# A change to a kernel

A Trainium2 kernel in raw Bass. Each change is traced through the code before it is run; then its result is given, and at the end why.

## The inputs

From the reference program:

~~~python
D_MODEL = 1024
BATCH = 1
SEQ = 512
DEPTH = 2
N_MIXERS = 2
PLE_DIM = 256
CONV_DIM = D_MODEL
CONV_WIDTH = 31
HEAD_DIM = 64
HEADS_PER_GROUP = 8
DILATION_GROUPS = ((128, 1), (512, 4), (2048, 16))
N_GROUPS = len(DILATION_GROUPS)
QKV_DIM = N_GROUPS * HEADS_PER_GROUP * HEAD_DIM
ATTN_OUT_DIM = HEADS_PER_GROUP * HEAD_DIM
BLOCK = 128
ROPE_THETA = 500000.0
ROT_DIM = HEAD_DIM // 4
EPS = 1e-6
NEG_INF = -1e30
N_CONV_LAYERS = (DEPTH + 1) // 2
N_ATTN_LAYERS = DEPTH // 2
OUT_SCALE = (2.0 * DEPTH) ** -0.5
PLE_SCALE = 0.5
DEPTH_2 = 1
CHUNK = 64
ATT_HEADS = 8
ATT_KV_HEADS = 2
ATT_HEAD_DIM = 64
IDX_HEADS = 8
IDX_HEAD_DIM = 64
TOPK_MAX = 256
Q_BLOCK = 128
MLSTM_HEADS = 4
MLSTM_QK_DIM = 64
MLSTM_V_DIM = 128
CONV_WIDTH_2 = 4
MIX_A = ATT_HEADS * ATT_HEAD_DIM
MIX_B = MLSTM_HEADS * MLSTM_V_DIM
D_FF = 2816
D_IN = sum(SPLIT_WIDTHS)
_drawn_inputs = setup_inputs
def setup_inputs(seed=0):
    out = dict(first_inputs(seed))
    for name, value in second_inputs(seed + 1).items():
        if name != "x":
            out[name + "_2"] = value
    return out
def setup_inputs(seed=0):
    import zlib
    import numpy as np
    out = dict(_drawn_inputs(seed))
    spreads = {}
    factors = {'norm_g': 7.191,
     'conv_dw_b': 5.406,
     'conv_ln_g': 8.0,
     'conv_ln_b': 8.0,
     'attn_q_norm': 8.0,
     'attn_k_norm': 8.0,
     'ple_norm_g': 33.731,
     'ffn1_norm_2': 5.276,
     'mix_norm_2': 3.849,
     'q_norm_2': 94.389,
     'k_norm_2': 92.637,
     'idx_k_norm_2': 112.232,
     'conv_b_2': 28.871,
     'b_i_2': 200.0,
     'b_f_2': 39.472,
     'm_head_norm_2': 64.0,
     'ffn2_norm_2': 23.702}
    for name, (base, spread) in spreads.items():
        noise = np.random.default_rng([zlib.crc32(name.encode()), seed]).standard_normal(out[name].shape)
        drawn = base * np.exp(spread * noise) if base else spread * noise
        out[name] = __import__('jax').numpy.asarray(drawn.astype(out[name].dtype))
    for name, factor in factors.items():
        out[name] = (out[name] * factor).astype(out[name].dtype)
    return out
~~~

## The kernel

This version passes the check below. Parts that the changes do not touch are left out, as marked.

~~~python
from collections import defaultdict
from contextlib import ExitStack, contextmanager
import numpy as np
import concourse.bass as bass
from concourse import mybir
P = 128
S = 512
D = 1024
KC = D // P
RING = 4
AHEAD = 3
EPS = 1e-6
NEG = -1e30
TAKEN = -3e38
CONV_W = 31
D_FF = 2816
FF = D_FF // P
HEAD = 64
# ... lines 19 to 43 left out
READS = (8, 8, 8, 8, 40, 4, 8, FF, 8, 28, 16, 4, 8, FF, 8)
TILES = (32, 4, 8, 8, 40, 4, 8, 2 * FF, 24, 28, 16, 4, 8, 2 * FF, 24)
TILES0 = [sum(TILES[:n]) for n in range(15)]
READ0 = [4 + sum(READS[:n]) for n in range(15)]
# ... lines 48 to 59 left out
class Counts:
    def __init__(self):
        self.n, self.rate, self.i = defaultdict(int), {}, None
    def at(self, sem, off=0):
        v = self.n.get(sem, 0) + off
        if self.i is not None and self.rate.get(sem, 0):
            if v <= 0 and not isinstance(sem, str):
                raise ValueError(f"a wait in a loop against {v}: {sem.name}")
            return self.i * self.rate[sem] + v
        return v
    def up(self, sem, by=1):
        self.n[sem] = self.n.get(sem, 0) + by
        return self.at(sem)
    @contextmanager
    def repeat(self, eng, times, rates):
        before = dict(self.n)
        self.rate = rates
        with eng.Fori(0, times) as i:
            self.i = i
            yield i
        self.i = None
        made = {s: v - before.get(s, 0) for s, v in self.n.items() if v != before.get(s, 0)}
        if made != {s: r for s, r in rates.items() if r}:
            raise ValueError("rates: " + str({(s if isinstance(s, str) else s.name): r for s, r in made.items()}))
        for s, r in made.items():
            self.n[s] = before.get(s, 0) + r * times
SLOTS = 10
QK_TILES = (0, 1, 3, 4, 5, 6)
V_TILES = (2, 7, 8)
SUM_SLOT = {t + 1: n for n, t in enumerate(QK_TILES)}
V_SLOT = {t + 1: g for g, t in enumerate(V_TILES)}
# ... lines 91 to 101 left out
FILL_NO = {u: n for n, u in enumerate(FILL)}
# ... lines 103 to 105 left out
BAND = [(HALF_BAND * b, min(HALF_BAND * b + HEAD, P)) for b in range(NQ)] + [(0, P)] * 2
BAND_AT = [HEAD * b for b in range(NQ)] + [NQ * HEAD, NQ * HEAD + P]
PT_COLUMNS = NQ * HEAD + 2 * P
TIMES = {"chunk": 4 * len(QK_TILES), "unit": 4 * UNITS, "step": 4 * (UNITS + 1)}
def build(nc, weights, x_in, ple_in, pos_in, params_in, consts_in, masks_in, out, spill):
    ctx = ExitStack()
    with ctx:
        def sb(name, shape, dt=F32):
            return ctx.enter_context(nc.sbuf_tensor(name, shape, dt))
        def sem(name):
            return ctx.enter_context(nc.semaphore(name))
        sb("edge", [P, LINE - LINE // 4])
        X = sb("X", [P, KC, S])
# ... lines 119 to 121 left out
        H_hi, H_lo = scope(("H_hi", [P, KC, S], F32R), ("H_lo", [P, KC, S], F32R))
        yb_hi, yb_lo, ds_P, ds_PT, ds_acc = scope(
            ("yb_hi", [P, 4, S], F32R), ("yb_lo", [P, 4, S], F32R), ("ds_P", [P, 2, S], F32), ("ds_PT", [P, 2, S], F32),
            ("ds_acc", [P, 9 * P], F32))
# ... lines 126 to 132 stand in the diff
        tmp = sb("tmp", [P, 2, S])
        var = sb("var", [P, S])
        r0 = sb("r0", [P, S])
        rs = sb("rs", [P, S])
        rx = sb("rx", [P, S])
# ... lines 138 to 145 left out
        with ExitStack() as s_first:
# ... lines 147 to 158 left out
            (at_raw, at_pair, at_near, at_far, at_T, at_SG, at_Sm, at_PT, at_Yh, at_Yl, at_V, at_st) = scope(
                ("at_raw", [P, 12, S], F32), ("at_pair", [P, 2, S], F32), ("at_near", [P, 4, S], F32), ("at_far", [P, 2 * P], F32),
# ... lines 161 to 163 left out
        mid_hi, mid_lo = scope(("mid_hi", [P, FF, S], F32R), ("mid_lo", [P, FF, S], F32R))
        m_hi, m_lo = scope(("m_hi", [P, KC, S], F32R), ("m_lo", [P, KC, S], F32R))
        with ExitStack() as s_mix:
# ... lines 167 to 173 left out
            with ExitStack() as s_ml:
                ml_U, ml_k, ml_m, ml_h, ml_EB, ml_cT = [s_ml.enter_context(nc.sbuf_tensor(n, sh, F32)) for n, sh in (
                    ("ml_U", [P, 12, S]), ("ml_k", [HEAD, MH, S]), ("ml_m", [HEAD, S]), ("ml_h", [P, S]),
# ... lines 177 to 182 left out
        landed = [sem(f"landed{i}") for i in range(RING)]
        x_loaded = [sem(f"x_loaded{q}") for q in range(4)]
        par_loaded, late_loaded, con_loaded, ple_loaded, mask_loaded, pos_loaded = (sem(n) for n in (
            "par_loaded", "late_loaded", "con_loaded", "ple_loaded", "mask_loaded", "pos_loaded"))
# ... lines 187 to 193 stand in the diff
        act_chain = sem("act_chain")
        dve_chain = sem("dve_chain")
        gated = sem("gated")
        sq_done = sem("sq_done")
# ... lines 198 to 217 left out
        pair_loaded = [sem(f"pair_loaded{i}") for i in range(2)]
        n_done = sem("n_done")
# ... lines 220 to 251 left out
        def begin(k, stage):
            k.n[tile_done], k.n[read_out] = TILES0[stage], READ0[stage]
        def stage_end(eng, own, k, stage):
# ... lines 255 to 261 stand in the diff
                return
            eng.drain().then_inc(ended[own], 1)
            k.up(ended[own])
            for other in ended:
                if other != own:
                    eng.wait_ge(ended[other], k.up(ended[other]))
        def unit_home(a, u):
            if a == 3 and u % 3 == 2:
                return at_raw[:, 0:2, :].rearrange("p a s -> p (a s)")[:, 0:768]
            return at_Sm[:, (u % 3 if a == 3 else u % 2), :]
        def unit_rows(u):
            return slice(HEAD * (u % 2), HEAD * (u % 2) + HEAD), u // 2
# ... lines 274 to 306 left out
        def attention_over(k, chunk=(), unit=(), step=()):
            for kind, sems in (("chunk", chunk), ("unit", unit), ("step", step)):
                for s in sems:
                    k.n[s] = k.n.get(s, 0) + TIMES[kind]
# ... lines 311 to 321 left out
        def _(sp):
            for u in range(RING):
                sp.dma_start(w_raw[:, u, :], weights[u]).then_inc(landed[u], 16)
            for q in range(2):
                sp.dma_start(pl_raw[:, 2 * q:2 * q + 2, :], ple_in[q]).then_inc(ple_loaded, 16)
            sp.dma_start(par[:, PARAMS["w_mq"]:NPARAM], params_in[:, PARAMS["w_mq"]:NPARAM]).then_inc(late_loaded, 16)
# ... lines 328 to 337 stand in the diff
                sp.dma_start(out[:, m:m + 1, :], X[:, m:m + 1, :]).then_inc(stored, 16)
# ... lines 339 to 356 stand in the diff
            k.up(x_summed)
            def link(instr):
                instr.then_inc(act_chain, 1)
                act.wait_ge(act_chain, k.up(act_chain))
            def copy(out_ap, in_ap):
                return act.activation(out_ap, in_ap, ACT.Copy)
            def prep():
                n = k.n.get("prep", 0)
                s = n % RING
# ... lines 366 to 372 stand in the diff
            def square(src):
                n = k.n.get(sq_done, 0)
                if n >= 2:
                    act.wait_ge(sq_used, k.at(sq_done, -1))
# ... lines 377 to 380 left out
            def guess(bank, scale, made=None, times=1):
                made = x_totalled if made is None else made
                act.wait_ge(made, k.up(made, times))
                if k.n.get(r0_done, 0):
                    act.wait_ge(rs_done, k.at(r0_done))
                link(act.activation(r0[:, :], ps[:, bank, :], ACT.Ln, bias=col("eps"), scale=scale))
                act.activation(r0[:, :], r0[:, :], ACT.Exp, scale=-0.5).then_inc(r0_done, 1)
                k.up(r0_done)
            def guess_var():
                act.wait_ge(var_done, k.up(var_done))
                link(act.activation(r0[:, :], var[:, :], ACT.Ln))
                act.activation(r0[:, :], r0[:, :], ACT.Exp, scale=-0.5).then_inc(r0_done, 1)
                k.up(r0_done)
            def square_x(m, n=1):
                act.wait_ge(x_summed, k.at(x_summed))
                if k.n.get(r0_done, 0):
# ... lines 397 to 401 left out
            def new_x(m, n, hi, gain, made):
                act.wait_ge(made, k.up(made))
                if hi is not None:
                    for j in range(m, m + n):
                        act.activation(hi[:, j, :], X[:, j, :], ACT.Copy, scale=col(gain, j)).then_inc(split_hi, 1)
                        k.up(split_hi)
                square_x(m, n)
            def split(dst, src_slot=None, src=None):
                act.wait_ge(tmp_done, k.up(tmp_done))
                copy(dst, tmp[:, src_slot, :] if src is None else src).then_inc(split_hi, 1)
                k.up(split_hi)
            def norm():
                logs()
                guess(4, 1.0 / D)
                for c in range(KC):
                    split(H_hi[:, c, :], c % 2)
            def ple(hi, gain):
                prep()
                logs()
                guess(4, 1.0 / D)
# ... lines 422 to 439 left out
            def ffn_up():
                logs()
                guess(4, 1.0 / D)
                with k.repeat(act, FF // 2, {scaled: 2, tmp_done: 2, gated: 2, split_hi: 2, **prep_rates(4)}) as i:
                    for j in range(2):
# ... lines 445 to 450 left out
                        copy(chunk(mid_hi, 2 * i + j), tmp[:, j:j + 1, :]).then_inc(split_hi, 1)
# ... lines 452 to 474 left out
            copy(pl_hi[:, :, :], pl_raw[:, :, :]).then_inc(act_out, 1)
            k.up(act_out)
            k.up(dve_out)
            def conv_gate(c):
                act.wait_ge(tile_done, CONV_DONE["s", c])
# ... lines 480 to 482 left out
            for c in range(KC):
                prep()
                act.wait_ge(read_out, k.up(read_out))
                copy(cv_yh[:, c % 2, PAD:PAD + S], cv_a[:, c % 2, :]).then_inc(y_hi, 1)
# ... lines 487 to 489 left out
                for n, t in enumerate(DVE_TAPS[c][0:2]):
                    act.activation(cv_acc[:, n, t:S], cv_a[:, c % 2, 0:S - t], ACT.Copy if n else ACT.Identity,
                                   bias=0.0 if n else col("taps", 32 * c + CONV_W),
                                   scale=col("taps", 32 * c + CONV_W - 1 - t)).then_inc(taps_begun, 1)
# ... lines 494 to 498 left out
                act.wait_ge(tile_done, CONV_DONE["g", c])
# ... lines 500 to 507 left out
            def projected(t):
                act.wait_ge(tile_done, k.up(tile_done))
                for q in range(2):
# ... lines 511 to 513 left out
                    copy(dst, src).then_inc(read_out, 1)
# ... lines 515 to 524 left out
            for c in range(KC):
                act.wait_ge(n_done, k.up(n_done))
# ... lines 527 to 566 left out
            for c in range(5):
                a = c - 1
                for j in range(SLOTS):
# ... lines 570 to 574 left out
                    for step in ((1, 2) if c == 4 else (2, 1)):
                        if a < 0 or not 0 <= j - step < UNITS:
                            continue
                        if step == 2:
# ... lines 579 to 585 left out
                            copy(at_PT[:, u % 2, NQ * HEAD:PT_COLUMNS], turned[:, S:S + 2 * P]).then_inc(pt_done, 1)
# ... lines 587 to 594 left out
                    if v is not None:
                        pair = c if j else a
                        act.wait_ge(v_turned, GROUPS * pair + v + 1)
                        copy(at_V[:, 3 * (pair % 2) + v, :], ps[:, 1, :]).then_inc(v_copied, 1)
# ... lines 599 to 603 left out
                    if c < 4:
# ... lines 605 to 613 left out
                        else:
                            act.wait_ge(tile_done, k.at(tile_done))
                            raw = at_raw[:, 6 * (c % 2) + QK_TILES.index(j), :]
                            copy(raw, ps[:, slot_bank(j), :]).then_inc(read_out, 1)
# ... lines 618 to 656 left out
            for t in range(13):
                if t == 2:
                    act.wait_ge(small_turned, 1)
                    act.activation(IW[:, :, 0:8], ps[:, 4, :].rearrange("p (b r) -> p b r", r=P)[:, :, 0:8],
                                   ACT.Copy, scale=(HEAD ** -0.5) * (8 ** -0.5)).then_inc(small_copied, 1)
# ... lines 662 to 672 left out
                if t == 10:
                    act.wait_ge(small_turned, 2)
                    copy(ml_cT[:, :, 0:4], ps[:, 4, 0:16].rearrange("p (b h) -> p b h", h=4)).then_inc(small_copied, 1)
                if t == 12:
                    act.wait_ge(v_turned, V0 + 1)
                    copy(ml_U[:, 4, :], ps[:, 5, :]).then_inc(v_copied, 1)
# ... lines 679 to 688 left out
                if t >= RAW_TILES:
# ... lines 690 to 693 left out
                    act.wait_ge(tile_done, k.up(tile_done))
                    copy(first_out(t), ps[:, bank_of(TILES0[9] + t), :]).then_inc(read_out, 1)
                    k.up(read_out)
                if 0 <= t - 4 < MH:
# ... lines 698 to 700 left out
                    copy(ml_k[:, h, :], ps[HEAD:P, 7, :]).then_inc(qk_copied, 1)
# ... lines 702 to 709 left out
            for s_ in range(15):
# ... lines 711 to 713 left out
                if s_ == 10:
                    act.wait_ge(v_turned, V0 + MH + 1)
                    copy(ds_kvi[:, 2, :], ps[:, 7, :]).then_inc(v_copied, 1)
                if s_ < 3:
                    act.wait_ge(v_turned, V0 + s_ + 2)
                    copy(ml_U[:, 5 + s_, :], ps[:, 5 if s_ == 0 else 7, :]).then_inc(v_copied, 1)
# ... lines 720 to 745 left out
                if s_ < len(MIX_TILES):
                    act.wait_ge(tile_done, k.up(tile_done))
# ... lines 748 to 765 left out
            for u in range(32):
# ... lines 767 to 770 left out
                copy(ds_PT[:, u % 2, 0:n], ps[:, 6 + u % 2, 0:n]).then_inc(pt_done, 1)
# ... lines 772 to 774 left out
                if u in FILL:
                    prep()
                    k.up(tile_done)
# ... lines 778 to 780 left out
                if u - 1 in FILL and FILL[u - 1][0] != "pb":
                    kind, n = FILL[u - 1]
                    act.wait_ge(tile_done, TILES0[10] + FILL_NO[u - 1] + 1)
                    copy(mb[:, n, :] if kind == "gb" else gate_a(n), ps[:, FILL_NO[u - 1] % 2, :]).then_inc(read_out, 1)
# ... lines 785 to 802 left out
            for m in range(4):
                prep()
                act.wait_ge(tmp_done, k.up(tmp_done))
                copy(m_hi[:, 2 * m:2 * m + 2, :], mb[:, 2 * m:2 * m + 2, :]).then_inc(split_hi, 1)
# ... lines 807 to 820 left out
        def _(dve):
            k = Counts()
            k.up(x_summed)
            def link(instr):
# ... lines 825 to 838 stand in the diff
                link(dve.tensor_scalar(var[:, :], ps[:, bank, :], scale, EPS, ALU.mult, ALU.add))
                refine(to)
            def refine(to):
                link(dve.tensor_tensor(to[:, :], r0[:, :], r0[:, :], ALU.mult))
                link(dve.scalar_tensor_tensor(to[:, :], to[:, :], -0.5, var[:, :], ALU.mult, ALU.mult))
                dve.scalar_tensor_tensor(to[:, :], to[:, :], 1.5, r0[:, :], ALU.add, ALU.mult).then_inc(rs_done, 1)
                dve.wait_ge(rs_done, k.up(rs_done))
            def head_var(bank):
                dve.wait_ge(sq_used, k.up(sq_used))
                dve.scalar_tensor_tensor(var[:, :], ps[:, bank, :], 1.0 / HEAD, ex[:, :], ALU.mult, ALU.add)\
# ... lines 849 to 853 left out
            def sum_x(n=1):
                dve.wait_ge(x_squared, k.up(x_squared))
                for j in range(n):
                    src = r0[:, :] if n == 1 else sq[:, j, :]
                    instr = dve.tensor_tensor(var[:, :], var[:, :], src, ALU.add)
# ... lines 859 to 862 left out
            def split_x(m, n, hi, lo, gain):
                if hi is not None:
                    for j in range(m, m + n):
                        dve.wait_ge(split_hi, k.up(split_hi))
                        dve.scalar_tensor_tensor(lo[:, j, :], X[:, j, :], col(gain, j), hi[:, j, :].bitcast(F32),
                                                 ALU.mult, ALU.subtract).then_inc(split_lo, 1)
                        k.up(split_lo)
                sum_x(n)
            def add_x(m, n, src, scale, made):
                dve.scalar_tensor_tensor(X[:, m:m + n, :], src, scale, X[:, m:m + n, :], ALU.mult, ALU.add)\
                    .then_inc(made, 1)
                dve.wait_ge(made, k.up(made))
            def split(dst, src, hi):
                dve.wait_ge(split_hi, k.up(split_hi))
                dve.tensor_tensor(dst, src, hi.bitcast(F32), ALU.subtract).then_inc(split_lo, 1)
                k.up(split_lo)
            def normed(gain, hi=H_hi, lo=H_lo, between=()):
# ... lines 880 to 890 left out
            def ple(pl_P, hi, lo, gain):
# ... lines 892 to 894 left out
                for u in range(KC):
# ... lines 896 to 898 left out
                    dve.wait_ge(tile_done, k.up(tile_done))
                    dve.tensor_tensor(tmp[:, v, :], ps[:, bank_of(k.n["prep"] - AHEAD - 1), :], rx[:, :], ALU.mult)\
# ... lines 901 to 908 left out
            def adds_to_x(parts, scale, hi, lo, gain, squared=True, between=None, moved=()):
# ... lines 910 to 918 left out
                for u in range(KC):
# ... lines 920 to 922 left out
                    first = parts == 1 and u < KC - 1
                    if not first:
                        aside(u)
                    dve.wait_ge(tile_done, k.up(tile_done, parts))
# ... lines 927 to 931 left out
            def ffn_up():
                newton(4, 1.0 / D, rx)
                with k.repeat(dve, FF // 2, {scaled: 2, read_out: 2, tmp_done: 2, gated: 2, split_hi: 2, split_lo: 2,
                                             tile_done: 4, **prep_rates(4)}) as i:
                    for j in range(2):
                        prep()
                        dve.wait_ge(tile_done, k.up(tile_done))
                        dve.tensor_tensor(sq[:, j, :], ps[:, bank_of(k.n["prep"] - AHEAD - 1), :], rx[:, :],
                                          ALU.mult).then_inc(scaled, 1)
                        k.up(scaled)
                        prep()
                        dve.wait_ge(tile_done, k.up(tile_done))
                        dve.tensor_tensor(tmp[:, j, :], ps[:, bank_of(k.n["prep"] - AHEAD - 1), :], rx[:, :],
                                          ALU.mult).then_inc(read_out, 1)
# ... lines 946 to 968 left out
            for c in range(KC):
# ... lines 970 to 975 left out
                dve.tensor_tensor(cv_yl[:, c % 2, PAD:PAD + S], a, cv_yh[:, c % 2, PAD:PAD + S].bitcast(F32),
                                  ALU.subtract).then_inc(y_lo, 1)
# ... lines 978 to 996 left out
                dve.wait_ge(tile_done, CONV_DONE["d", c])
                dve.tensor_tensor(cv_Y[:, c, :], cv_acc[:, 0, :], ps[:, 5, :], ALU.add).then_inc(y_done, 1)
# ... lines 999 to 1003 left out
            for c in range(KC):
                dve.scalar_tensor_tensor(cv_Y[:, c, :], ps[:, 6, :], -1.0 / D, cv_Y[:, c, :], ALU.mult, ALU.add)\
                    .then_inc(n_done, 1)
# ... lines 1007 to 1076 left out
            for c in range(5):
                a = c - 1
                for j in range(SLOTS):
                    if c < 4 and j - 1 in SUM_SLOT:
                        head_var(1)
                    if a >= 0 and 0 <= j <= UNITS:
# ... lines 1083 to 1086 left out
                        if u >= 0:
                            st, probs = at_st[:, u % 4, :], unit_home(a, u)
                            link(dve.tensor_tensor_reduce(
                                out=probs[:, S:S + 2 * P], in0=ps[:, far_bank(a, u), 0:2 * P], in1=at_far[:, :],
                                scale=HEAD ** -0.5, scalar=TAKEN, op0=ALU.add, op1=ALU.max, accum_out=st[:, 3:4]))
# ... lines 1092 to 1094 left out
                        if j < UNITS:
                            dve.tensor_tensor_reduce(
                                out=unit_home(a, j)[:, 0:S], in0=ps[:, near_bank(a, j), :], in1=at_near[:, j // 2, :],
                                scale=HEAD ** -0.5, scalar=TAKEN, op0=ALU.add, op1=ALU.max,
                                accum_out=at_st[:, j % 4, 0:1]).then_inc(near_done, 1)
                    if c < 4:
                        prep()
                        if c == 0 and j == 0:
                            newton(4, 1.0 / D, rx)
# ... lines 1104 to 1106 left out
                        dve.wait_ge(e_done, UNITS * a + u + 1)
                        link(dve.reciprocal(st[:, 3:4], st[:, 2:3]))
                        dve.tensor_scalar(probs, probs, st[:, 3:4], None, ALU.mult).then_inc(p_done, 1)
                    if c < 4:
# ... lines 1111 to 1116 stand in the diff
                            dve.tensor_tensor(at_SG[:, c % 2, :], ps[:, slot_bank(j), :], rx[:, :], ALU.mult).then_inc(read_out, 1)
                        elif j in V_TILES:
                            g = V_TILES.index(j)
                            if g == 2 or g == 0 and c:
                                dve.wait_ge(v_turned, GROUPS * c + (g == 2))
                            dve.tensor_tensor(value_rows(c, g), ps[:, slot_bank(j), :], rx[:, :], ALU.mult).then_inc(read_out, 1)
                    if c < 4 and j - 1 in SUM_SLOT:
                        head_newton()
                        n = SUM_SLOT[j - 1]
                        raw, pair = at_raw[:, 6 * (c % 2) + n, :], at_pair[:, n % 2, :]
                        even, odd = ((at_C[:, :], at_S[:, :]), (at_T[:, 0, :], at_T[:, 1, :]))[n % 2]
                        dve.wait_ge(pair_loaded[n % 2], 64 * (3 * c + n // 2 + 1))
                        dve.tensor_tensor(pair, pair, odd, ALU.mult)
                        link(dve.tensor_tensor(raw, raw, even, ALU.mult))
                        link(dve.tensor_tensor(raw, raw, pair, ALU.add))
                        dve.tensor_tensor(raw, raw, rs[:, :], ALU.mult).then_inc(n_done, 1)
                        dve.wait_ge(n_done, k.up(n_done))
# ... lines 1134 to 1140 left out
            for m in range(4):
# ... lines 1142 to 1144 left out
                dve.wait_ge(tile_done, k.up(tile_done))
# ... lines 1146 to 1163 left out
            def first_raw(t):
                dve.wait_ge(tile_done, TILES0[9] + t + 1)
# ... lines 1166 to 1197 left out
            def masked(u):
# ... lines 1199 to 1204 left out
                link(dve.tensor_tensor_reduce(out=ds_P[:, u % 2, 0:n], in0=ps[:, 4 + u % 2, 0:n], in1=bias,
                                              scale=HEAD ** -0.5, scalar=TAKEN, op0=ALU.add, op1=ALU.max,
# ... lines 1207 to 1216 left out
            for t in range(13):
# ... lines 1218 to 1239 left out
                if t == MH + 1:
# ... lines 1241 to 1244 left out
                    dve.tensor_scalar(ml_g[:, 1, :], ml_g[:, 1, :], par[0:4, PARAMS["b_f"]:PARAMS["b_f"] + 1],
                                      None, ALU.add).then_inc(gates_in, 1)
                if t == 7:
# ... lines 1248 to 1255 left out
                    dve.tensor_tensor(ml_m[32:32 + MH, :], ml_m[0:MH, :], g[:, 2, :], ALU.subtract).then_inc(gates_done, 1)
                if t == IDX_TILE + 2:
                    newton(4, 1.0 / HEAD, rs, sq_used)
                    dve.scalar_tensor_tensor(ds_kvi[:, 1, :], ds_kvi[:, 1, :], col("idx_norm"), rs[:, :], ALU.mult,
                                             ALU.mult).then_inc(n_done, 1)
# ... lines 1261 to 1264 left out
            for s_ in range(15):
                h, phase = divmod(s_, 3)
                if s_ - 1 in HEAD_SUMS:
                    dve.wait_ge(sq_used, k.up(sq_used))
                    dve.tensor_scalar(var[:, :], ps[:, 7, :], 1.0 / (P if HEAD_SUMS[s_ - 1][0] == "h" else HEAD), EPS,
                                      ALU.mult, ALU.add).then_inc(var_done, 1)
# ... lines 1271 to 1298 left out
                if s_ - 1 in HEAD_SUMS:
                    kind, m = HEAD_SUMS[s_ - 1]
                    head_newton()
                    if kind == "c":
                        src, gain = dsa_chunk(m)
                        dve.scalar_tensor_tensor(src, src, col(gain), rs[:, :], ALU.mult, ALU.mult)\
                            .then_inc(n_done, 1)
                        dve.wait_ge(n_done, k.up(n_done))
# ... lines 1307 to 1318 left out
            def gate(u):
                m = FILL[u][1]
                dve.wait_ge(tile_done, TILES0[10] + FILL_NO[u] + 1)
# ... lines 1322 to 1327 left out
            def out_lo(c):
                dve.wait_ge(split_hi, k.up(split_hi))
                q = slice(c * P, (c + 1) * P)
                dve.tensor_tensor(ya_lo[:, :, q], ps[:, 2 + c % 2, :].rearrange("p (c q) -> p c q", q=P),
                                  ya_hi[:, :, q].bitcast(F32), ALU.subtract).then_inc(split_lo, 1)
                k.up(split_lo)
            for u in range(32):
# ... lines 1335 to 1344 left out
                for b, rounds in UNIT_ROUNDS.get(u, ()):
                    for _ in range(rounds):
                        top_eight(allowed(b))
                    if all(b != other for n in range(u + 1, 32) for other, _ in UNIT_ROUNDS.get(n, ())):
# ... lines 1349 to 1354 left out
            for m in range(4):
                prep()
                dve.wait_ge(gated, k.up(gated))
                dve.wait_ge(tile_done, k.up(tile_done))
# ... lines 1359 to 1361 left out
                dve.tensor_tensor(y, y, g, ALU.add).then_inc(tmp_done, 1)
# ... lines 1363 to 1376 left out
        @block.tensor
        def _(pe):
            k = Counts()
            k.up(x_summed)
# ... lines 1381 to 1387 stand in the diff
                    for n, (b, x_hi, x_lo) in enumerate(blocks):
                        if between is not None:
                            between(n)
# ... lines 1391 to 1397 stand in the diff
                                           skip_group_check=between is not None)
                mm.then_inc(tile_done, 1)
# ... lines 1400 to 1412 stand in the diff
                    if b == KC - 1:
                        mm.then_inc(tile_done, 1)
                        if which == 0 and first_done is not None:
                            first_done()
            def by_turns():
                return [(which, b) for b in range(KC) for which in range(2)]
            def held_back(late, filling):
                first, second = [(0, b) for b in range(KC)], [(1, b) for b in range(KC)]
                return first[:KC - late] + second[:filling] + first[KC - late:] + second[filling:]
            def arrivals(per=1):
                return [k.n[split_lo] - KC // per + 1 + n // per for n in range(KC)]
            def blocks(hi, lo, n=KC, at=0, first=0):
                return [(first + b, hi[:, at + b, :], lo[:, at + b, :]) for b in range(n)]
            def single(hi, lo, arriving=None, least=0, between=None):
                pe.wait_ge(read_out, max(least, k.at(read_out, -3)))
                tile([(bank_of(k.n["tile"]), True, True, blocks(hi, lo))], arriving, between=between)
                k.up(read_out)
            def pair(hi, lo, arriving=None):
                pe.wait_ge(read_out, k.at(read_out, -1))
                for n in range(2):
                    tile([(bank_of(k.n["tile"]), True, True, blocks(hi, lo))], None if n else arriving)
# ... lines 1434 to 1448 left out
            def ple(hi, lo, late, filling, least=(0,) * KC):
                pe.wait_ge(read_out, max(least[1], k.at(read_out, -2)))
                two_tiles([bank_of(k.n["tile"] + n) for n in range(2)], hi, lo, arrivals(), held_back(late, filling), norm)
                k.up(read_out, 2)
                for u in range(2, KC):
                    single(hi, lo, None, least[u])
                squared()
                k.up(split_lo, KC)
            def down(first, last_pair):
                for m in range(KC):
                    pe.wait_ge(read_out, max(first if m // 2 % 2 == last_pair // 2 else first - 1, k.at(read_out, -3)))
                    for part in range(3):
                        n = min(KC, FF - KC * part)
                        made = [k.n[split_lo] - FF + 1 + KC * part + b for b in range(n)]
# ... lines 1463 to 1465 left out
            def up():
                for u in range(2):
                    pe.wait_ge(read_out, k.at(read_out, -1))
                    tile([(bank_of(k.n["tile"]), True, True, blocks(H_hi, H_lo))], None if u else arrivals())
                    if u == 0:
# ... lines 1471 to 1477 stand in the diff
            begin(k, 0)
            pe.wait_ge(con_loaded, 16)
            for q in range(4):
                pe.wait_ge(sq_done, k.up(sq_done))
# ... lines 1482 to 1490 left out
            for c in range(KC):
                if c + 1 < KC:
                    a = 2 * ((c + 1) % 2)
                    if c:
                        pe.wait_ge(read_out, READ0[0] + c)
# ... lines 1496 to 1504 left out
                tile([(5, True, True, [(n, cv_yh[:, c % 2, PAD - t:PAD - t + S], cv_yl[:, c % 2, PAD - t:PAD - t + S])
                                       for n, t in enumerate(PE_TAPS[c])])])
# ... lines 1507 to 1513 left out
            def project(t, at, room):
                pe.wait_ge(read_out, room)
                tile([(at + m, True, True, blocks(pl_hi, pl_lo, n=2, at=2 * (t // 2), first=2 * m)) for m in range(4)])
                k.up(read_out, 2)
            project(0, 0, READ0[1])
# ... lines 1519 to 1522 left out
            k.up(n_done, KC)
# ... lines 1524 to 1536 left out
            pe.wait_ge(read_out, READ0[1] + 6)
# ... lines 1538 to 1552 left out
            def step_scores(a, v):
                near, far = (v + 1 if v + 1 < UNITS else None), (v if v >= 0 else None)
                q = 6 * (a % 2)
                if near is not None:
                    rows, r = unit_rows(near)
                    if near == 0:
                        pe.wait_ge(n_done, normed + len(QK_TILES) * a + 2)
# ... lines 1560 to 1563 left out
                    mm = pe.matmul(ps[:, near_bank(a, near), :], at_raw[rows, q, r:S:4], at_raw[rows, q + 1, :],
                                   start=True, stop=True)
                if far is not None:
                    rows, r = unit_rows(far)
                    if far == 0:
                        pe.wait_ge(n_done, normed + len(QK_TILES) * (a + 1))
                    if a == 3 and far == 1:
                        pe.wait_ge(v_copied, GROUPS * 4)
                        pe.wait_ge(var_done, 4 * len(QK_TILES))
                    elif UNITS * a + far:
                        pe.wait_ge(m_done, UNITS * a + far - (a == 3 and far > 1))
                    for g in (1, 2):
                        mm = pe.matmul(ps[:, far_bank(a, far), (g - 1) * P:g * P], at_raw[rows, q + 2 * g, r:S:4],
                                       at_raw[rows, q + 2 * g + 1, r:S:4], start=True, stop=True)
                mm.then_inc(s_done, 1)
            def two_values(a, first):
                if first == 0:
# ... lines 1581 to 1583 left out
                pe.wait_ge(pt_done, UNITS * a + first + 2)
                r = unit_rows(first)[1]
                for b in (4, 5, 0, 1, 2, 3):
                    for u in (first, first + 1):
# ... lines 1588 to 1605 left out
                if j % 2 and 0 <= j - 3 < UNITS:
                    two_values(a, j - 3)
                if 0 <= j - 1 < UNITS:
                    turn_probs(a, j - 1)
# ... lines 1610 to 1616 stand in the diff
                return mm
            for c in range(5):
# ... lines 1619 to 1625 stand in the diff
                        pe.wait_ge(read_out, k.at(read_out, -1))
                        tile([(slot_bank(j), True, True, blocks(H_hi, H_lo))], arrivals() if first else None)
                        k.up(read_out)
                        if first:
# ... lines 1630 to 1638 left out
                    if c < 4 and j in V_SLOT:
# ... lines 1640 to 1643 left out
                        else:
                            pe.wait_ge(var_done, len(QK_TILES) * c + (2, 6)[g])
# ... lines 1646 to 1649 left out
                    if c < 4 and j in SUM_SLOT:
                        n = len(QK_TILES) * c + SUM_SLOT[j]
# ... lines 1652 to 1656 left out
                    if c < 4 and j == SLOTS - 1:
                        step_scores(c, -1)
            attention_over(k, unit=(near_done, m_done, p_done, t_done, pt_done, o_done), step=(s_done,), chunk=(r0_done, rs_done, n_done, var_done))
            k.up(split_lo, 4)
            stage_end(pe, "pe", k, 4)
            begin(k, 5)
            first_projection(1, range(3))
# ... lines 1664 to 1671 stand in the diff
                tile([(2 * (m % 2) + n, True, True, blocks(at_Yh, at_Yl, n=4, first=4 * n)) for n in range(2)])
                k.up(read_out)
            squared(4)
            k.up(split_lo, KC)
            stage_end(pe, "pe", k, 5)
            begin(k, 6)
            ple(G_hi, G_lo, 4, 4, [READ0[6] - 1] * 2 + [READ0[6]] * 2 + [0] * 4)
# ... lines 1679 to 1683 left out
            down(READ0[8], bank_of(TILES0[8] - 2))
# ... lines 1685 to 1695 left out
            def index_pairs(b):
                def pair(n):
                    if n % 2 == 0:
                        return
                    if n == 1 and b == 1:
                        pe.wait_ge(read_out, k.at(read_out))
                        pe.wait_ge(n_done, k.up(n_done))
# ... lines 1703 to 1705 left out
                    for h in (n - 1, n):
                        rows = slice(HEAD * (h % 2), HEAD * (h % 2) + HEAD)
# ... lines 1708 to 1712 left out
            for t in range(13):
                if t == RAW_TILES:
                    k.up(split_lo, KC)
                if t < RAW_TILES:
                    single(H_hi, H_lo, None if t else arrivals(), READ0[9] - 3 + bank_of(k.n["tile"]))
                elif t == RAW_TILES:
                    pe.wait_ge(read_out, max(READ0[9] - 3 + bank_of(k.n["tile"]), k.at(read_out, -2)))
# ... lines 1720 to 1764 left out
            for s_ in range(15):
                h, phase = divmod(s_, 3)
                if s_ == 14:
                    pe.wait_ge(n_done, k.at(n_done, 5))
# ... lines 1769 to 1873 left out
            pe.wait_ge(read_out, max(READ0[12] - 1, k.at(read_out, -2)))
# ... lines 1875 to 1919 left out
    at = [0]
# ... lines 1921 to 2029 left out
~~~

## The check

Each version is built for the chip and then run in the instruction-level simulator with its race detector on. The run must end, and the outputs must be finite and agree with the reference within bounds. A version can fail by a data race, a semaphore race, a deadlock, NaN or inf, wrong values, a read of memory that it has not written, or a refusal by the build. The simulator fills memory that was never written with NaN and refuses most reads of bytes that still belong to an earlier tile.

## Change 1, to the kernel above

~~~diff
--- before.py
+++ after.py
@@ -126,7 +126,7 @@
         sb("H_room", [P, 2 * KC, S])
         w_raw = sb("w_raw", [P, RING, D])
         w_hi = sb("w_hi", [P, RING, D], F32R)
-        w_lo = sb("w_lo", [P, RING, D], F32R)
+        w_lo = sb("w_lo", [P, RING, D])
         par = sb("par", [P, PARAM_ROW])
         con = sb("con", [P, NCONST])
         sq = sb("sq", [P, 2, S])
@@ -187,7 +187,7 @@
         stored, spilled, restored, x_kept, x_back = (sem(n) for n in (
             "stored", "spilled", "restored", "x_kept", "x_back"))
         hi_done = sem("hi_done")
-        lo_done = sem("lo_done")
+        lo_landed = [sem(f"lo_landed{i}") for i in range(RING)]
         tile_done = sem("tile_done")
         read_out = sem("read_out")
         ended = {e: sem(f"ended_{e}") for e in ("act", "dve", "pe", "pool")}
@@ -255,7 +255,7 @@
             for s, v in k.n.items():
                 if stage == 9 and s in (s_done, m_done, e_done, p_done):
                     continue
-                if v and s not in (tile_done, read_out, "prep", "tile") and s not in landed:
+                if v and s not in (tile_done, read_out, "prep", "tile") and s not in landed + lo_landed:
                     if followed.setdefault((stage, s), v) != v:
                         raise ValueError(f"stage {stage}, {own}: {s.name} {v}, others {followed[stage, s]}")
             if stage not in BARRIERS:
@@ -328,10 +328,10 @@
             n_tiles = sum(TILES)
             with sp.Fori(1, n_tiles // RING) as i:
                 for u in range(RING):
-                    sp.wait_ge(lo_done, RING * i + u - RING + 1)
+                    sp.wait_ge(lo_landed[u], 16 * i)
                     sp.dma_start(w_raw[:, u, :], weights[RING * i + u]).then_inc(landed[u], 16)
             for n in range(n_tiles // RING * RING, n_tiles + AHEAD):
-                sp.wait_ge(lo_done, n - RING + 1)
+                sp.wait_ge(lo_landed[n % RING], 16 * (n // RING))
                 sp.dma_start(w_raw[:, n % RING, :], weights[n % N_TILES]).then_inc(landed[n % RING], 16)
             for m in range(KC):
                 sp.wait_ge(read_out, READ0[LAST] + m + 1)
@@ -339,18 +339,30 @@
             sp.wait_ge(stored, 16 * KC)
         @block.gpsimd
         def _(pool):
+            def low(n):
+                u = n % RING
+                pool.wait_ge(hi_done, n + 1)
+                pool.dma_start(w_lo[:, u, :], w_raw[:, u, :], accum_op=ALU.add).then_inc(lo_landed[u], 16)
+            first = TILES0[4] + AHEAD + 1
+            for n in range(first):
+                low(n)
             pool.wait_ge(dve_out, PAIR_CLEARED)
             for c in range(4):
-                for i, j in enumerate(QK_TILES):
-                    n = len(QK_TILES) * c + i
-                    raw = at_raw[:, 6 * (c % 2) + i, :]
-                    pool.wait_ge(read_out, READ0[4] + SLOTS * c + j + 1)
-                    if n >= 2:
-                        pool.wait_ge(n_done, KC + n - 1)
-                    for h in range(2):
-                        for to, of in ((0, 8), (8, 0)):
-                            pool.dma_start(at_pair[h * HEAD + to:h * HEAD + to + 8, n % 2, :],
-                                           raw[h * HEAD + of:h * HEAD + of + 8, :]).then_inc(pair_loaded[n % 2], 16)
+                for j in range(SLOTS):
+                    if j in QK_TILES:
+                        i = QK_TILES.index(j)
+                        n = len(QK_TILES) * c + i
+                        raw = at_raw[:, 6 * (c % 2) + i, :]
+                        pool.wait_ge(read_out, READ0[4] + SLOTS * c + j + 1)
+                        if n >= 2:
+                            pool.wait_ge(n_done, KC + n - 1)
+                        for h in range(2):
+                            for to, of in ((0, 8), (8, 0)):
+                                pool.dma_start(at_pair[h * HEAD + to:h * HEAD + to + 8, n % 2, :],
+                                               raw[h * HEAD + of:h * HEAD + of + 8, :]).then_inc(pair_loaded[n % 2], 16)
+                    low(first + SLOTS * c + j)
+            for n in range(first + 4 * SLOTS, sum(TILES)):
+                low(n)
         @block.scalar
         def _(act):
             k = Counts()
@@ -366,7 +378,8 @@
                 act.wait_ge(landed[s], k.up(landed[s], 16))
                 if n >= RING:
                     act.wait_ge(tile_done, k.at("prep", 1 - RING))
-                copy(w_hi[:, s, :], w_raw[:, s, :]).then_inc(hi_done, 1)
+                copy(w_hi[:, s, :], w_raw[:, s, :])
+                act.activation(w_lo[:, s, :].bitcast(F32R), w_raw[:, s, :], ACT.Copy, scale=-1.0).then_inc(hi_done, 1)
                 k.up("prep")
             def prep_rates(tiles, **more):
                 return {"prep": tiles, **{landed[s]: 4 * tiles for s in range(RING)}}
@@ -825,14 +838,9 @@
                 instr.then_inc(dve_chain, 1)
                 dve.wait_ge(dve_chain, k.up(dve_chain))
             def prep():
-                n = k.n.get("prep", 0)
-                s = n % RING
-                dve.wait_ge(hi_done, k.up(hi_done))
-                dve.tensor_tensor(w_lo[:, s, :], w_raw[:, s, :], w_hi[:, s, :].bitcast(F32), ALU.subtract)\
-                    .then_inc(lo_done, 1)
                 k.up("prep")
             def prep_rates(tiles):
-                return {"prep": tiles, hi_done: tiles}
+                return {"prep": tiles}
             def newton(bank, scale, to, made=None, times=1):
                 k.up(x_totalled if made is None else made, times)
                 dve.wait_ge(r0_done, k.up(r0_done))
@@ -1111,6 +1119,7 @@
                         k.up(tile_done)
                         k.up(read_out)
                         if j == 9 or j in V_TILES:
+                            dve.wait_ge(read_out, k.at(read_out, -1))
                             dve.wait_ge(tile_done, k.at(tile_done))
                         if j == 9:
                             dve.wait_ge(v_turned, GROUPS * c + 2)
@@ -1381,7 +1390,7 @@
             def tile(groups, arriving=None, room=None, between=None):
                 s = k.n.get("tile", 0) % RING
                 k.up("tile")
-                pe.wait_ge(lo_done, k.up(lo_done))
+                pe.wait_ge(lo_landed[s], k.up(lo_landed[s], 16))
                 for bank, first, last, blocks in groups:
                     if room is not None and bank in room:
                         pe.wait_ge(read_out, room[bank])
@@ -1391,7 +1400,7 @@
                         if arriving is not None:
                             pe.wait_ge(split_lo, arriving[n])
                         wh = w_hi[:, s, b * P:(b + 1) * P]
-                        wl = w_lo[:, s, b * P:(b + 1) * P]
+                        wl = w_lo[:, s, b * P:(b + 1) * P].bitcast(F32R)
                         for q, (w, x) in enumerate(((wh, x_hi), (wh, x_lo), (wl, x_hi))):
                             mm = pe.matmul(ps[:, bank, :], w, x, start=first and n == 0 and q == 0,
                                            stop=last and n == len(blocks) - 1 and q == 2,
@@ -1400,13 +1409,13 @@
             def two_tiles(banks, hi, lo, arriving, order, first_done=None):
                 slots = [(k.n["tile"] + n) % RING for n in range(2)]
                 k.up("tile", 2)
-                ready = [k.up(lo_done), k.up(lo_done)]
+                ready = [k.up(lo_landed[s], 16) for s in slots]
                 for which, b in order:
                     if b == 0:
-                        pe.wait_ge(lo_done, ready[which])
+                        pe.wait_ge(lo_landed[slots[which]], ready[which])
                     pe.wait_ge(split_lo, arriving[b])
                     wh = w_hi[:, slots[which], b * P:(b + 1) * P]
-                    wl = w_lo[:, slots[which], b * P:(b + 1) * P]
+                    wl = w_lo[:, slots[which], b * P:(b + 1) * P].bitcast(F32R)
                     for q, (w, x) in enumerate(((wh, hi), (wh, lo), (wl, hi))):
                         mm = pe.matmul(ps[:, banks[which], :], w, x[:, b, :], start=b == 0 and q == 0,
                                        stop=b == KC - 1 and q == 2, skip_group_check=True)
@@ -1471,7 +1480,7 @@
                         norm()
                     tile([(bank_of(k.n["tile"]), True, True, blocks(H_hi, H_lo))])
                     k.up(read_out)
-                with k.repeat(pe, FF // 2 - 1, {"tile": 4, lo_done: 4, read_out: 2}):
+                with k.repeat(pe, FF // 2 - 1, {"tile": 4, read_out: 2, **{lo: 16 for lo in lo_landed}}):
                     for u in range(2):
                         pair(H_hi, H_lo)
                 k.up(split_lo, FF)
@@ -1610,7 +1619,8 @@
             def first_projection(n, pairs):
                 s = k.n["tile"] % RING
                 for b in pairs:
-                    wh, wl = (w[:, s, (4 * n + b) * P:(4 * n + b + 1) * P] for w in (w_hi, w_lo))
+                    wh = w_hi[:, s, (4 * n + b) * P:(4 * n + b + 1) * P]
+                    wl = w_lo[:, s, (4 * n + b) * P:(4 * n + b + 1) * P].bitcast(F32R)
                     for q, (w, x) in enumerate(((wh, at_Yh), (wh, at_Yl), (wl, at_Yh))):
                         mm = pe.matmul(ps[:, n, :], w, x[:, b, :], start=b == 0 and q == 0, stop=b == 3 and q == 2,
                                        skip_group_check=True)
@@ -1619,7 +1629,8 @@
                 a = c - 1
                 for j in range(SLOTS):
                     if c == 4 and j == 9:
-                        pe.wait_ge(lo_done, k.n[lo_done] + 1)
+                        s = k.n["tile"] % RING
+                        pe.wait_ge(lo_landed[s], k.n[lo_landed[s]] + 16)
                         first_projection(0, range(3))
                     if c < 4:
                         first = c == 0 and j == 0
@@ -1664,8 +1675,8 @@
             pe.wait_ge(split_lo, k.at(split_lo))
             first_projection(0, (3,))
             first_projection(1, (3,)).then_inc(tile_done, 1)
+            k.up(lo_landed[k.n["tile"] % RING], 16)
             k.up("tile")
-            k.up(lo_done)
             k.up(read_out)
             for m in range(1, 4):
                 pe.wait_ge(read_out, k.at(read_out, -1))
~~~

### Trace

1. Hunks in order, what each alters.
   - `w_lo` becomes plain F32 with the same shape [P, RING, D].
   - `lo_done` becomes four semaphores `lo_landed[0..3]`.
   - The `stage_end` bookkeeping exempts `landed + lo_landed`.
   - SP's refill of `w_raw` waits on `lo_landed[u]` in units of 16.
   - Pool gains `low(n)`, an accumulating DMA from `w_raw` into `w_lo`, interleaved with the pair DMAs.
   - ACT `prep` also writes `w_lo = -w_raw` through an F32R view, and `hi_done` moves to that second write.
   - DVE `prep` keeps only its counter, and its `prep_rates` drops `hi_done`.
   - DVE gains a `read_out` wait for slots 9, 2, 7 and 8.
   - PE `tile`, `two_tiles`, the `up` loop and `first_projection` use `lo_landed` and bitcast `w_lo` to F32R.

2. Arithmetic of `w_lo`. ACT writes `w_hi` as F32R of w, then `scale=-1.0` through `.bitcast(F32R)`, which gives minus the same rounded value. The DMA adds `w_raw`, leaving w - hi, the quantity DVE computed before. Had the view been F32, the sum would be zero; the bitcast prevents that. Who initialises `w_lo` before the accumulate reads it? ACT, on every tile, released by `hi_done`.

3. Legality of the DMA. The Trainium skill's DMA page ties accumulation to the GpSimd queue and says that an F32R destination always casts. Here it is `pool.dma_start(..., accum_op=ALU.add)` from F32 to F32, so no cast is involved. The same page warns that nothing else may touch the destination bytes while an accumulate is in flight. The later writer is ACT's prep n+4; it waits for `tile_done` at `k.at("prep", 1 - RING)`. For n = 4 that is 4 - 3 = 1, so tile 0 is complete, and tile 0 waited for the full 16 on `lo_landed[0]`. The bytes are quiet by then.

4. Is `w_hi` finished when PE reads it, given that its copy no longer increments anything? The ACT queue is strict FIFO and the next ACT write carries `hi_done`; Pool waits `hi_done >= n + 1`, and PE waits for the DMA that follows. The kernel already orders earlier writes through a later completion on the same engine (`pair` before the chained `raw` write on DVE). Neither ACT write reads the other's output.

5. SP counts. Loop trip i = 1, u = 0 loads tile 4 after `lo_landed[0] >= 16`, which is tile 0. A middle trip i = 30 needs 480, thirty uses of slot u, tiles u to 116 + u. Sum(TILES) is 296, so the loop ends at i = 73, and the tail is n = 296, 297, 298. Those need 16 * 74 = 1184; Pool issues low(0..295), 74 per slot. The wait is met exactly. ACT's read of `w_raw` is also past, because `hi_done` precedes the DMA.

6. PE counts. `tile` uses slot `tile % 4` and raises that slot by 16, so tile 0 waits 16 and tile 4 waits 32 on slot 0. `two_tiles` takes two distinct adjacent slots. In `up`, each loop trip runs two `pair` calls, four tiles, so each slot rises by 16. The rates `{lo: 16 for lo in lo_landed}` match what `repeat` checks. In DVE's repeat only "prep" remains, matching its new `prep_rates`.

7. `first_projection`. TILES0[5] = 32 + 4 + 8 + 8 + 40 = 92, slot 0. Tiles 0 to 88 give 23 uses, and the wait asks for 24 * 16 = 384, which is low(92). The later `k.up(lo_landed[k.n["tile"] % RING], 16)` stands before `k.up("tile")`, so it raises slot 0. Tile 93 then uses slot 1.

8. Can Pool's order deadlock? TILES0[4] = 52, so `first` is 56 and low(0..55) precede `dve_out`. Slot c = 0, j = 0 waits for the read of tile 52, already supplied, then issues low(56). In general Pool waits for the read of tile T and then issues low(T + 4), while PE needs only tiles up to T for that read. At j = 3, n = 2 waits `n_done >= 9`; DVE makes it at j = 2 from chunk 0, whose pair DMAs came at j = 0, and tile 54 is already supplied. At c = 1, j = 0, n = 6 needs 13, made at c = 0, j = 7, with lows through 65 issued. The last low here is 56 + 39 = 95, and 96 to 295 follow with no other Pool waits. No cycle appears.

9. Does one semaphore carry two DMAs in flight? low(n + 4) needs prep n + 4, hence tile n done, hence low(n) landed. Each slot therefore has one accumulate in flight, as the DMA page requires.

10. Waits removed with DVE's `prep`: `hi_done` tied DVE to ACT's progress, and `lo_done` tied PE to DVE's. `read_out` is raised by both ACT and DVE in stage 4. Without `hi_done`, DVE's read at j = 2 could count before ACT's at j = 1. The new line `dve.wait_ge(read_out, k.at(read_out, -1))` asks for 36 + 2 = 38 at c = 0, j = 2, where READ0[4] = 36. That is ACT's read at j = 1, so this order is restored. At j = 7 it waits for ACT's j = 6; at 8 and 9 for DVE's own earlier reads. ACT's j = 6 needs nothing from DVE's j = 7, so no hang follows.

11. The opposite order, ACT's j = 3 after DVE's j = 2, was never supplied by DVE's removed wait, which pointed from ACT to DVE. The left-out lines of that ACT slot decide it.

12. Stage 10 has the same shape: ACT raises `read_out` for the fills other than "pb", and DVE's `gate` handles "pb". Could `gate` raise a count before ACT's previous fill? Its deciding lines after `dve.wait_ge(tile_done, TILES0[10] + FILL_NO[u] + 1)` are left out. Whether the gate operands bring their own wait on ACT cannot be read. This remains the main open exposure.

13. `ffn_up`: DVE writes `sq` after the `newton` wait on `r0_done`, and the repeat's rates show `gated` and `split_hi` each counted twice per trip. How `sq` and `tmp` are handed back lies partly in left-out lines.

14. The F32R operand for PE is last written by an F32 DMA. Its value is the exact residue of an F32R rounding. The Trainium skill does not say that the producer's dtype is inspected, so a refusal is not established.

15. Weighing: no printed line yields a certain fault. The riskiest new access is the in-place accumulate on `w_lo`, closed by `pool.wait_ge(hi_done, n + 1)` before it and `pe.wait_ge(lo_landed[s], k.up(lo_landed[s], 16))` after it. A lost ACT-to-DVE order in stage 10 is the chief remaining risk, with the F32R producer next. The forecast is that the version passes.

Verdict before the run: it passes the check (chance of passing: 63 in 100).

### Result

The version passed the check. It also gave the right result on a Trainium2 chip.

## Why change 1 passed

A near version failed with a semaphore race:

~~~text
SemaphoreRace: DVE (I-4087) increments semaphore 125:read_out from 38 to 39 and is not ordered after Activation (I-1400)'s wait for it >= 38, which can be met by Activation (I-1398) (incremented it to 38) and also by this update: on hardware the wait may pass after either.
~~~

From that version to this one:

~~~diff
--- before.py
+++ after.py
@@ -1120,4 +1120,5 @@
                         k.up(read_out)
                         if j == 9 or j in V_TILES:
+                            dve.wait_ge(read_out, k.at(read_out, -1))
                             dve.wait_ge(tile_done, k.at(tile_done))
                         if j == 9:
~~~

The place where the near version broke was the shared counter `read_out` in stage 4, which ACT raises for the `QK_TILES` slots and DVE for slots 2, 7, 8 and 9. READ0[4] is 36, so at c = 0 ACT's slots 0 and 1 make 37 and 38, and DVE's slot 2 makes 39.

The near version lacks one line. Its message says that ACT I-1400 waits for `>= 38`, that ACT I-1398 raised the count to 38, and that DVE I-4087's step to 39 is not ordered after that wait. If DVE counted first, the wait could pass before ACT's slot 1 copy had counted. I-4087 is likely DVE's slot 2 multiply; ACT's wait stands in left-out lines.

The added `dve.wait_ge(read_out, k.at(read_out, -1))` comes after `k.up(read_out)`, so it asks for 39 - 1 = 38 before DVE increments.

In the kernel before the change, the likely protection was `dve.wait_ge(hi_done, k.up(hi_done))` in DVE's `prep`, which tied DVE to ACT's progress; ACT's `prep` call in that loop is not printed. The change removed that wait with the subtraction.

The deciding rule comes from the message: an increment that could also meet a wait must not be free to come first. The repair does not make DVE wait for ACT's wait itself; it orders DVE's step after the count has reached 38, so that step can no longer be what meets the wait. The near version on the chip: not run.

The trace in hindsight. Step 10 decided it: it listed the waits lost with DVE's `prep`, saw that slot 2's read could count first, and recounted 36 + 2 = 38.

One statement is false. Step 6 says "In DVE's repeat only "prep" remains". That repeat also lists `scaled`, `read_out`, `tmp_done`, `gated`, `split_hi`, `split_lo` and `tile_done`; "prep" is alone only in `prep_rates`.

Steps 11, 12 and 13 rested on left-out lines, and step 12's claim that `gate` handles "pb" was a guess. The pass, build included, settles the stage 10 doubt, the F32R producer doubt of step 14 and the deadlock doubt of step 8 for the check; the right result on the chip is one separate observation. Step 15 ranked the accumulate as riskiest, while the near version broke at `read_out`.

To carry over. When a change removes one engine's wait on another, check each semaphore that both engines increment: the removed wait may have been all that kept their counts in order.
